# A change to a kernel

A Trainium2 kernel in Tile for eight cores. Each change is traced through the code before it is run; then its result is given, and at the end why.

## The inputs

From the reference program:

~~~python
D_MODEL = 1024
BATCH = 1
SEQ = 256
DEPTH = 1
HEAD_DIM = 64
ROT_DIM = HEAD_DIM // 4
ROPE_THETA = 500000.0
N_HEADS_A = 8
MOBA_BLOCK = 256
MOBA_TOPK = 3
MOBA_CHUNK = 64
DIL_PAIRS = ((128, 1), (512, 4), (2048, 16))
HEADS_PER_GROUP_B = 4
N_HEADS_B = HEADS_PER_GROUP_B * len(DIL_PAIRS)
WIDTH_A = N_HEADS_A * HEAD_DIM
WIDTH_B = N_HEADS_B * HEAD_DIM
WIDTH_B_OUT = HEADS_PER_GROUP_B * HEAD_DIM
IN_COLS = 3 * WIDTH_A + 3 * WIDTH_B + 2 * D_MODEL
N_EXPERTS = 32
TOP_K = 4
D_FF = D_MODEL
SWIGLU_LIMIT = 7.0
SWIGLU_ALPHA = 1.702
EXPERT_BLOCK = 128
NORM_EPS = 1e-5
kernel_name = "moba_dilated_gated_moe_hybrid"
_drawn_inputs = setup_float32
def setup_float32(seed: int = 0) -> dict:
    key = jax.random.key(0)
    ks = jax.random.split(key, 20)
    f32 = jnp.float32
    nrm = lambda k, shape, s: jax.random.normal(k, shape, f32) * s
    L, D, E, F = DEPTH, D_MODEL, N_EXPERTS, D_FF
    return {
        "x": nrm(ks[0], (BATCH, SEQ, D), 1.0),
        "ln_mix_g": 1.0 + nrm(ks[1], (L, D), 0.02),
        "w_in": nrm(ks[2], (L, D, IN_COLS), D ** -0.5),
        "b_gate_a": nrm(ks[3], (L, D), 0.02),
        "b_gate_b": nrm(ks[4], (L, D), 0.02),
        "w_o_a": nrm(ks[5], (L, WIDTH_A, D), WIDTH_A ** -0.5),
        "w_o_b": nrm(ks[6], (L, WIDTH_B_OUT, D), WIDTH_B_OUT ** -0.5),
        "w_out": nrm(ks[7], (L, D, D), D ** -0.5),
        "ln_ffn_g": 1.0 + nrm(ks[8], (L, D), 0.02),
        "w_router": nrm(ks[9], (L, D, E), D ** -0.5),
        "b_router": nrm(ks[10], (L, E), 0.01),
        "w_gate": nrm(ks[11], (L, E, D, F), D ** -0.5),
        "b_gate": nrm(ks[12], (L, E, F), 0.01),
        "w_up": nrm(ks[13], (L, E, D, F), D ** -0.5),
        "b_up": nrm(ks[14], (L, E, F), 0.01),
        "w_down": nrm(ks[15], (L, E, F, D), F ** -0.5),
        "b_down": nrm(ks[16], (L, E, D), 0.01),
        "ln_final_g": 1.0 + nrm(ks[17], (D,), 0.02),
    }
def setup_float32(seed=0):
    import zlib
    import numpy as np
    out = dict(_drawn_inputs(seed))
    spreads = {}
    factors = {'b_gate_a': 8.0,
     'b_gate_b': 21.472,
     'b_gate': 23.994,
     'b_up': 34.946,
     'b_down': 22.798,
     'ln_final_g': 23.799,
     'ln_mix_g': 2.675,
     'b_router': 3.093}
    for name, (base, spread) in spreads.items():
        noise = np.random.default_rng([zlib.crc32(name.encode()), seed]).standard_normal(out[name].shape)
        drawn = base * np.exp(spread * noise) if base else spread * noise
        out[name] = __import__('jax').numpy.asarray(drawn.astype(out[name].dtype))
    for name, factor in factors.items():
        out[name] = (out[name] * factor).astype(out[name].dtype)
    return out
def setup_inputs():
    return {k: jnp.asarray(v).astype(jnp.bfloat16) for k, v in setup_float32(0).items()}
~~~

## The kernel

This version passes the check below. Parts that the changes do not touch are left out, as marked.

~~~python
import numpy as np
import ml_dtypes
from concourse import mybir
import concourse.bass as bass
SH = ("core_a", "core_b", "hbm")
PAIR = ("core_a", "core_b")
ALL = [list(range(8))]
F32 = mybir.dt.float32
F16 = mybir.dt.float16
BF = mybir.dt.bfloat16
I32 = mybir.dt.int32
ALU = mybir.AluOpType
ACTF = mybir.ActivationFunctionType
AX = mybir.AxisListType
EPS = 1e-5
NEG = -1e30
NSLOT = 17
def input_shard_spec():
    return {
        "b_gate_a": (None, PAIR),
        "b_gate_b": (None, PAIR),
        "w_o_a": (None, None, PAIR),
        "w_o_b": (None, None, PAIR),
        "w_out": (None, PAIR, None),
        "w_gate": (None, SH, None, None),
        "b_gate": (None, SH, None),
        "w_up": (None, SH, None, None),
        "b_up": (None, SH, None),
        "w_down": (None, SH, None, None),
        "b_down": (None, SH, None),
    }
def _rope_table():
    inv = 500000.0 ** (-np.arange(8, dtype=np.float64) / 8)
    ang = np.arange(256)[None, :] * inv[:, None]
    C = np.ones((64, 256))
    S = np.zeros((64, 256))
    for j in range(8):
        C[j] = C[j + 8] = np.cos(ang[j])
        S[j] = -np.sin(ang[j])
        S[j + 8] = np.sin(ang[j])
    return np.concatenate([C, S], 1).astype(np.float16)
def kernel(tc, ins, outs):
# ... lines 43 to 46 left out
    with tc.sbuf_pool(name="wts", bufs=1) as wp, tc.sbuf_pool(name="sb", bufs=1) as sb, \
            tc.sbuf_pool(name="wk", bufs=2) as wk, tc.psum_pool(name="ps", bufs=8) as pp:
        def ps(shape, dt=F32):
            full = pp.tile([128, 512 if dt == F32 else 1024], dt, name="ps", tag="ps")
            n = int(np.prod(shape[1:]))
            v = full[0:shape[0], 0:n]
            if len(shape) == 3:
                v = v.rearrange("p (a b) -> p a b", a=shape[1])
            return v
        def slot(name, dt=BF):
            return wp.tile([128, 4096], dt, name=name, tag="w", bufs=NSLOT)
        def v2(ap, a):
            return ap.rearrange("p (a b) -> p a b", a=a)
        slA = slot("slA")
        slB = slot("slB", F16)
        winq = v2(slot("winq")[:], 8)
        wing = v2(slot("wing")[:, 0:2048], 8)
        send = slot("send", F16)[0:64].rearrange("p (h d u t) -> p h d u t", h=4, d=2, u=2)
        recv = slot("recv", F16)[0:64].rearrange("p (r u t) -> p r u t", r=8, u=2)
        slR = slot("slR", F16)[0:64].rearrange("p (u t) -> p u t", u=16)
        slG = slot("slG")
        slP = slot("slP", F16)
        slH = slot("slH")
        slO = slot("slO", F16)
        o_all = v2(slO[0:64, 0:3072], 8)
        slP6 = v2(slO[0:64, 0:1536], 6)
        x_sb = v2(slA[:, 0:2048], 2)
        sp.dma_start(out=x_sb, in_=ins["x"][0].rearrange("(t p) d -> p t d", p=128))
        vec = sb.tile([16, 128], BF, name="vec")
        vecg = sb.tile([4, 128], BF, name="vecg")
        warm = sb.tile([128, 1], F32, name="warm")
        dve.memset(warm[:], 0.0)
        act.dma_start(out=vec[0:8, :], in_=ins["ln_mix_g"][0].rearrange("(k p) -> k p", p=128))
        act.activation(out=warm[:], in_=warm[:], func=ACTF.Exp)
        act.dma_start(out=vec[8:16, :], in_=ins["ln_ffn_g"][0].rearrange("(k p) -> k p", p=128))
# ... lines 82 to 85 left out
        for hf in range(2):
# ... lines 87 to 91 left out
        rope = sb.tile([64, 512], F16, name="rope")
        sp.dma_start(out=rope[:], in_=rope_d[:, :])
        woa = v2(slH[0:64, 0:2048], 8)
        wob = v2(slH[0:64, 2048:3072], 4)
        sp.dma_start(out=woa, in_=ins["w_o_a"][0].rearrange("(h p) c -> p h c", p=64))
        sp.dma_start(out=wob, in_=ins["w_o_b"][0].rearrange("(h p) c -> p h c", p=64))
        wout = v2(sb.tile([128, 2048], BF, name="wout", tag="xT")[:], 2)
        sp.dma_start(out=wout, in_=ins["w_out"][0].rearrange("(i p) c -> p i c", p=128))
        xsh = sb.tile([128, 256], BF, name="xsh")
        for t in range(2):
            sp.dma_start(out=xsh[t * 64:(t + 1) * 64, :],
                         in_=ins["x"][0].rearrange("(n a) (c f) -> n (a c) f", a=16, c=4)
                         [bass.ds(pid + t * 8, 1)].rearrange("n q f -> q (n f)"))
        half = sb.tile([128, 2], F32, name="halfc")
        dve.memset(half[:], -0.5)
        onesf = sb.tile([128, 512], F16, name="onesf")
        dve.memset(onesf[:], 1.0)
        ones = onesf[:, 0:128]
        cst = sb.tile([128, 960], F16, name="cst")
# ... lines 111 to 115 left out
        identb = sb.tile([128, 128], BF, name="identb")
# ... lines 117 to 120 left out
        perm = sb.tile([64, 64], F16, name="perm")
# ... lines 122 to 129 left out
        def late_constants():
            pool.affine_select(out=maskA, in_=v2(zer, 2), pattern=[[128, 2], [-1, 256]], compare_op=ALU.is_ge, fill=NEG,
                               base=0, channel_multiplier=1)
            di = sb.tile([128, 256], I32, name="di", tag="G")
            dm = sb.tile([128, 256], I32, name="dm", tag="Cw")
# ... lines 135 to 153 left out
            pool.affine_select(out=s8, in_=s8, pattern=[[-1, 512]], compare_op=ALU.is_ge, fill=0.0, base=63,
                               channel_multiplier=64)
        def late_loads():
            pool.dma_start(out=wr[:], in_=ins["w_router"][0].rearrange("(k p) e -> p k e", p=128))
            pool.dma_start(out=br[:], in_=ins["b_router"][0:1, :].partition_broadcast(128).rearrange("p o e -> p (o e)")
                           if len(ins["b_router"][0:1, :].partition_broadcast(128).shape) == 3
                           else ins["b_router"][0:1, :].partition_broadcast(128))
            pool.dma_start(out=gf4[:], in_=ins["ln_final_g"][:].rearrange("(h c f) -> c h f", h=2, c=4))
            pool.dma_start(out=bgu[0:8, 0:4, :], in_=ins["b_gate"][0].rearrange("e (k p) -> k e p", p=128))
            pool.dma_start(out=bgu[0:8, 4:8, :], in_=ins["b_up"][0].rearrange("e (k p) -> k e p", p=128))
            pool.dma_start(out=bd[0:4, :], in_=ins["b_down"][0])
        wr = sb.tile([128, 8, 32], BF, name="wr")
        br = sb.tile([128, 32], BF, name="br")
        gf4 = sb.tile([4, 2, 128], BF, name="gf4")
        bgu = sb.tile([128, 8, 128], BF, name="bgu")
        bd = sb.tile([4, 1024], BF, name="bd")
        ss = sb.tile([128, 2], F32, name="ss")
        j0 = wk.tile([128, 1024], F16, name="junk", bufs=1)
        act.activation(out=j0[:], in_=x_sb[:, 0, :], func=ACTF.Square, accum_out=ss[:, 0:1])
        j1 = wk.tile([128, 1024], F16, name="junk2", bufs=1)
        dve.scalar_tensor_tensor(j1[:], x_sb[:, 1, :], 1.0, x_sb[:, 1, :], ALU.mult, ALU.mult, accum_out=ss[:, 1:2])
        ms = sb.tile([128, 2], F32, name="ms")
        dve.tensor_scalar(ms[:], ss[:], 1.0 / 1024, EPS, ALU.mult, ALU.add)
        rstd = sb.tile([128, 2], F32, name="rstd")
        pool.tensor_tensor(rstd[:], ms[:], half[:], ALU.pow)
        late_constants()
        late_loads()
        vps = ps([128, 16], BF)
        pe.transpose(vps, vec[0:16, :], identb[0:16, 0:16])
        vt = sb.tile([128, 20], F32, name="vt")
        dve.tensor_copy(vt[:, 0:16], vps)
        for t in range(2):
            dve.tensor_scalar(xs[:, t, :], x_sb[:, t, :], rstd[:, t:t + 1], None, ALU.mult)
        def transpose_all(src, dst, scale):
            for q in range(2):
                tp = ps([128, 1024], F16)
                for k in range(4):
                    for t in range(2):
                        pe.transpose(tp[:, k * 256 + t * 128:k * 256 + (t + 1) * 128], src(t, q * 4 + k), ident)
                for k in range(4):
                    kk = q * 4 + k
                    if scale is None:
                        if k % 2 == 0:
                            (act.copy if q else dve.tensor_copy)(dst[:, kk:kk + 2, :].rearrange("p a b -> p (a b)"),
                                                                tp[:, k * 256:(k + 2) * 256])
                    elif kk % 2 == 0:
                        dve.tensor_scalar(dst[:, kk, :], tp[:, k * 256:(k + 1) * 256], scale[:, kk:kk + 1], None, ALU.mult)
                    else:
                        act.activation(out=dst[:, kk, :], in_=tp[:, k * 256:(k + 1) * 256], func=ACTF.Copy,
                                       scale=scale[:, kk:kk + 1])
        transpose_all(lambda t, k: xs[:, t, k * 128:(k + 1) * 128], hT, vt[:, 0:8])
        pidv = dve.partition_id()
        par = pidv % 2
        for h in range(4):
            p_ = ps([64, 2, 256])
            for u in range(2):
                for k in range(8):
                    pe.matmul(p_[:, u, :], winq[:, k, u * 256 + h * 64:u * 256 + (h + 1) * 64], hT[:, k, :],
                              start=(k == 0), stop=(k == 7))
            act.copy(send[:, h, 0], p_)
            dve.tensor_copy(send[:, h, 1], p_)
        with tc.collective(replica_groups=ALL, shared_outs=[recv], sems=1) as cc:
            (sem,) = cc.sems
            n = cc.remote_dma_broadcast_einops(recv.rearrange("p r u t -> p r (u t)"),
                                               send.rearrange("p h d u t -> p (h d u t)"), remote_sem=sem,
                                               rearrange="R p (S f) -> S p R f")
            cc.wait_inc(sem, n, acquire=[recv])
        order = []
        for pr in range(2):
            for e in (2 * pr, 2 * pr + 1):
                for hf in range(2):
                    order += [("w_gate", e, hf), ("w_up", e, hf)]
            for hf in range(2):
                order += [("w_down", 2 * pr, hf), ("w_down", 2 * pr + 1, hf)]
        W = {}
        stream = []
        def pull(dst, src):
            d = sp.dma_start(out=dst, in_=src)
            if len(stream) >= 2:
                tc.add_manual_dep(d.ins, stream[-2].ins.name,
                                  mybir.DependencyInfo(mybir.DependencyClass.Sync, mybir.DependencyReason.DATA),
                                  reason="throttle")
            stream.append(d)
        def load_weights(n0, n1):
            for n, (nm, e, hf) in list(enumerate(order))[n0:n1]:
                wsrc = ins[nm][0, e].rearrange("(k p) f -> p k f", p=128)[:, :, hf * 512:(hf + 1) * 512]
                if n < len(order) - 1:
                    w = v2(slot("w")[:], 8)
                    pull(w, wsrc)
                    W[nm, e, hf] = [w[:, k, :] for k in range(8)]
                else:
                    W[nm, e, hf] = []
                    for q in range(2):
                        w = v2(slot("w")[:, 0:2048], 4)
                        pull(w, wsrc[:, q * 4:(q + 1) * 4, :])
                        W[nm, e, hf] += [w[:, k, :] for k in range(4)]
        load_weights(0, NSLOT - 11)
        fi = sb.tile([128, 16], F32, name="fi")
        dve.memset(fi[:], 0.0)
        dve.memset(fi[:, 0:1], 1.0)
        dve.memset(fi[:, 9:10], 1.0)
        flag = sb.tile([128, 3], F32, name="flag")
        dve.tensor_copy(flag[:, 0:1], fi[:, bass.ds(pidv, 1)])
        dve.tensor_copy(flag[:, 1:2], fi[:, bass.ds(par, 1)])
        dve.tensor_copy(flag[:, 2:3], fi[:, bass.ds(par + 8, 1)])
# ... lines 259 to 261 left out
        hbg = sb.tile([128, 4], F32, name="hbg")
        dve.tensor_scalar(hbg[:], gvp, 0.5, None, ALU.mult)
        hb2 = sb.tile([128, 2], F32, name="hb2")
# ... lines 265 to 269 left out
        tg = sb.tile([128, 2, 256], F32, name="tg")
# ... lines 271 to 274 left out
        wrg = sb.tile([128, 8, 32], F16, name="wrg")
        for k in range(8):
            pool.tensor_scalar(wrg[:, k, :], wr[:, k, :], vt[:, 8 + k:9 + k], None, ALU.mult)
        quad = sb.tile([128, 128], F32, name="quad")
        pool.affine_select(out=quad[:].rearrange("p (a b) -> p a b", b=4), in_=ones.rearrange("p (a b) -> p a b", b=4),
                           pattern=[[-4, 32], [0, 4]], compare_op=ALU.is_ge, fill=0.0, base=0, channel_multiplier=1)
        pool.affine_select(out=quad[:].rearrange("p (a b) -> p a b", b=4), in_=quad[:].rearrange("p (a b) -> p a b", b=4),
                           pattern=[[4, 32], [0, 4]], compare_op=ALU.is_ge, fill=0.0, base=3, channel_multiplier=-1)
        rep4 = sb.tile([4, 128], BF, name="rep4")
        dve.tensor_copy(rep4[:].rearrange("p (a b) -> p a b", b=4), ident[0:4, None, 0:4].broadcast_to([4, 32, 4]))
        qkA = slR[:, 0:2, :]
        dve.tensor_copy(qkA, recv[:, 0:2, bass.ds(par, 1), :].rearrange("p r u t -> p r (u t)"))
        vA = slR[:, 2, :]
        dve.tensor_copy(vA, recv[:, 2, bass.ds(par, 1), :].rearrange("p u t -> p (u t)"))
        flat = recv.rearrange("p r u t -> p (r u) t")
        C2 = rope[:, None, 0:256].broadcast_to([64, 2, 256])
        S2 = rope[:, None, 256:512].broadcast_to([64, 2, 256])
        def rope_of(raw, dst, t1, t2, sel=None):
            sw = ps([64, 2, 256])
            pe.matmul(sw, perm[:], raw, start=True, stop=True)
            dve.tensor_tensor(t1, raw, C2, ALU.mult)
            dve.tensor_tensor(t2, sw, S2, ALU.mult)
        qkr = sb.tile([64, 2, 256], F16, name="qkr")
        t1 = slR[:, 3:5, :]
        t2 = slR[:, 5:7, :]
        rope_of(qkA, qkr[:], t1, t2)
        dve.tensor_tensor(qkr[:], t1, t2, ALU.add)
        s1 = slR[:, 8:14, :]
        s2 = slP6
        for j in range(3):
            rope_of(flat[:, 6 + 2 * j:8 + 2 * j, :], s1[:, 2 * j:2 * j + 2, :], s1[:, 2 * j:2 * j + 2, :],
                    s2[:, 2 * j:2 * j + 2, :])
        qB = sb.tile([64, 3, 128], F16, name="qB")
        kB = sb.tile([64, 3, 256], F16, name="kB")
        dve.tensor_tensor(kB[:], s1[:, 3:6, :], s2[:, 3:6, :], ALU.add)
        dve.tensor_tensor(qB[:], s1[:, 0:3, bass.ds(par * 128, 128)], s2[:, 0:3, bass.ds(par * 128, 128)], ALU.add)
        dve.tensor_copy(maskB.rearrange("p (h x) -> p h x", h=1),
                        slG[:, 512:2048].rearrange("p (h x) -> p h x", h=2)[:, bass.ds(par, 1), :])
        sA = ps([128, 2, 256])
        pe.matmul(sA, identb[:], maskA, start=True, stop=False)
        for t in range(2):
            pe.matmul(sA[:, t, :], qkr[:, 0, t * 128:(t + 1) * 128], qkr[:, 1, :], start=False, stop=(t == 1))
        vtp = pp.tile([128, 1024], F16, name="ps", tag="ps")
        vv = vtp[:, 0:512].rearrange("p (t u d) -> p t u d", t=2, u=4)
# ... lines 319 to 322 left out
        V = sb.tile([128, 2, 4, 64], F16, name="V")
# ... lines 324 to 331 left out
        nm = sb.tile([128, 5], F32, name="nm")
        lsum = sb.tile([128, 4], F32, name="lsum")
        P = v2(slP[:, 0:1280], 5)
# ... lines 335 to 337 left out
        nb = sb.tile([128, 3], F32, name="nb")
# ... lines 339 to 345 left out
        nbx = sb.tile([128, 1], F32, name="nbx")
        dve.tensor_reduce(nbx[:], nm[:, 2:5], AX.X, ALU.max)
        dve.tensor_scalar(nb[:, 2:3], nbx[:], -0.125, None, ALU.mult)
        act.activation(out=P[:, 2:4, :], in_=sB0, func=ACTF.Exp, scale=0.125, bias=nb[:, 2:3], accum_out=lsum[:, 2:3])
        act.activation(out=P[:, 4, :], in_=sB1, func=ACTF.Exp, scale=0.125, bias=nb[:, 2:3], accum_out=lsum[:, 3:4])
        lr = sb.tile([128, 3], F32, name="lr")
        lB = sb.tile([128, 1], F32, name="lB")
        dve.reciprocal(lr[:, 0:2], lsum[:, 0:2])
        for t in range(2):
            dve.tensor_scalar(Pn[:, t, :], P[:, t, :], lr[:, t:t + 1], None, ALU.mult)
        tpA = ps([128, 2, 256], F16)
        for kt in range(2):
            for t in range(2):
# ... lines 359 to 368 left out
        oT = ps([64, 384])
        for kt in range(2):
            pe.matmul(oT[:, 0:256], V[:, kt, 0, :], PTa[:, kt, :], start=(kt == 0), stop=(kt == 1))
        for g in range(3):
            for kt in range(2):
                pe.matmul(oT[:, 256:384], V[:, kt, 1 + g, :], PTb[:, g * 2 + kt, :],
                          start=(g == 0 and kt == 0), stop=(g == 2 and kt == 1))
        o_my = sb.tile([64, 384], F16, name="o_my")
        act.copy(o_my[:], oT)
        with tc.collective(replica_groups=ALL, shared_outs=[o_all], sems=1) as cc:
            (sem,) = cc.sems
            n = cc.remote_dma_broadcast_einops(o_all, o_my[:], remote_sem=sem, repeat="R p f -> S p R f")
            cc.wait_inc(sem, n, acquire=[o_all])
        load_weights(NSLOT - 11, len(order))
        mp = ps([128, 2, 256])
        for i in range(2):
            cs = slice(i * 128, (i + 1) * 128)
            for c in range(8):
                pe.matmul(mp[:, i, :], woa[:, (c % 2) * 4 + c // 2, cs], o_all[:, c, 0:256], start=(c == 0), stop=False)
            for h in range(4):
                pe.matmul(mp[:, i, :], wob[:, h, cs], o_all[:, 2 * h:2 * h + 2, 256:384], start=False, stop=(h == 3))
        mixT = sb.tile([128, 2, 256], F16, name="mixT")
        dve.scalar_tensor_tensor(mixT[:], tg[:], 1.0, mp, ALU.add, ALU.mult)
        yx = sb.tile([128, 2, 1024], F16, name="yx", tag="A")
        rx = sb.tile([128, 8, 256], F16, name="rx", tag="B")
        for t in range(2):
            for hf in range(2):
                p_ = ps([128, 512])
                for i in range(2):
                    pe.matmul(p_, mixT[:, i, t * 128:(t + 1) * 128], wout[:, i, hf * 512:(hf + 1) * 512],
                              start=(i == 0), stop=(i == 1))
                if hf == 0:
                    act.activation(out=yx[:, t, 0:512], in_=p_, func=ACTF.Copy, scale=0.5)
                else:
                    dve.tensor_scalar(yx[:, t, 512:1024], p_, 0.5, None, ALU.mult)
        with tc.collective(replica_groups=ALL, shared_outs=[rx[:]], sems=1) as cc:
            (sem,) = cc.sems
            n = 0
            for t in range(2):
                n += cc.remote_dma_broadcast_einops(rx[t * 64:(t + 1) * 64], yx[:, t, :], remote_sem=sem,
                                                    rearrange="R (S a) (c f) -> S (a c) R f", sizes={"c": 4})
            cc.wait_inc(sem, n, acquire=[rx[:]])
        xps = ps([128, 256])
        pe.matmul(xps, identb[:], xsh[:], start=True, stop=False)
        for r in range(8):
            pe.matmul(xps, ident, rx[:, r, :], start=False, stop=(r == 7))
        x2m = sb.tile([128, 256], F16, name="x2m")
        act.copy(x2m[:], xps)
        x2 = sb.tile([128, 2, 1024], F16, name="x2")
        with tc.collective(replica_groups=ALL, shared_outs=[x2[:]], sems=1) as cc:
            (sem,) = cc.sems
            n = 0
            for t in range(2):
                n += cc.remote_dma_broadcast_einops(x2[:, t, :], x2m[t * 64:(t + 1) * 64, :], remote_sem=sem,
                                                    repeat="R (a c) f -> S (R a) (c f)", sizes={"c": 4})
            cc.wait_inc(sem, n, acquire=[x2[:]])
        x2T = sb.tile([128, 8, 256], F16, name="x2T", tag="xT")
        transpose_all(lambda t, k: x2[:, t, k * 128:(k + 1) * 128], x2T, None)
        ss2 = sb.tile([128, 2], F32, name="ss2")
        j2 = wk.tile([128, 1024], F16, name="junk", bufs=1)
        act.activation(out=j2[:], in_=x2[:, 0], func=ACTF.Square, accum_out=ss2[:, 0:1])
        j3 = wk.tile([128, 1024], F16, name="junk2", bufs=1)
        dve.scalar_tensor_tensor(j3[:], x2[:, 1], 1.0, x2[:, 1], ALU.mult, ALU.mult, accum_out=ss2[:, 1:2])
        ms2 = sb.tile([128, 2], F32, name="ms2")
        dve.tensor_scalar(ms2[:], ss2[:], 1.0 / 1024, EPS, ALU.mult, ALU.add)
        rstd2 = sb.tile([128, 2], F32, name="rstd2")
        pool.tensor_tensor(rstd2[:], ms2[:], half[:], ALU.pow)
        lp = ps([128, 2, 32])
        for t in range(2):
            for k in range(8):
                pe.matmul(lp[:, t, :], x2T[:, k, t * 128:(t + 1) * 128], wrg[:, k, :], start=(k == 0), stop=(k == 7))
        lg = sb.tile([128, 2, 32], F32, name="lg")
        top = sb.tile([128, 2, 8], F32, name="top")
        ntop = sb.tile([128, 2], F32, name="ntop")
        ex = sb.tile([128, 2, 32], F32, name="ex")
        msk = sb.tile([128, 2, 32], F16, name="msk")
        pm = sb.tile([128, 2, 32], F32, name="pm")
        lse = sb.tile([128, 2], F32, name="lse")
        rl = sb.tile([128, 2], F32, name="rl")
# ... lines 448 to 456 left out
        ml = sb.tile([128, 2, 4], F16, name="ml")
        dve.tensor_copy(ml[:], msk[:, :, bass.ds(pidv * 4, 4)])
        rp = ps([128, 2, 4])
        pe.matmul(rp[:, 0, :], upper, ml[:, 0, :], start=True, stop=True)
        pe.matmul(rp[:, 1, :], ones, ml[:, 0, :], start=True, stop=False)
        pe.matmul(rp[:, 1, :], upper, ml[:, 1, :], start=False, stop=True)
        big = sb.tile([128, 2, 4], F32, name="big")
        dve.tensor_scalar(big[:], ml[:], -10000.0, 10000.0, ALU.mult, ALU.add)
        rk = sb.tile([128, 2, 4], F32, name="rk")
        dve.tensor_tensor(rk[:], big[:], rp, ALU.add)
        O = sb.tile([128, 8, 64], F16, name="O")
        G = sb.tile([128, 2, 256], F16, name="G", tag="G")
        Cw = sb.tile([128, 8, 64], F16, name="Cw", tag="Cw")
        dve.tensor_tensor(O[:], iota[:, None, :].broadcast_to([128, 8, 64]),
# ... lines 471 to 474 left out
        xg = sb.tile([128, 8, 256], F16, name="xg")
# ... lines 476 to 483 left out
        aT = [None] * 4
        ysb = [None] * 2
        def gate_up(e):
            pgu = []
            for wi, nm_ in enumerate(("w_gate", "w_up")):
                p_ = ps([128, 512])
                pe.matmul(p_, bgu[0:8, wi * 4 + e, :], sel8[0:8, :], start=True, stop=False)
                pgu.append(p_)
            for hf in range(2):
                for wi, nm_ in enumerate(("w_gate", "w_up")):
                    for fb in range(4):
                        f = hf * 4 + fb
                        for k in range(8):
                            pe.matmul(pgu[wi][:, f * 64:(f + 1) * 64], W[nm_, e, hf][k][:, fb * 128:(fb + 1) * 128],
                                      xg[:, k, e * 64:(e + 1) * 64], start=False, stop=(f == 7 and k == 7))
            gh = mo[:, 0, :]
            dve.tensor_scalar(gh, pgu[0], 7.0, 0.5, ALU.min, ALU.mult)
            th = mo[:, 1, :]
            act.activation(out=th, in_=gh, func=ACTF.Tanh, scale=1.702)
            u = mo[:, 2, :]
            dve.tensor_scalar(u, pgu[1], 7.0, -7.0, ALU.min, ALU.max)
            sg = mo[:, 3, :]
            dve.scalar_tensor_tensor(sg, th, 1.0, gh, ALU.add, ALU.mult)
            a = wk.tile([128, 512], F16, name="a", bufs=4)
            dve.scalar_tensor_tensor(a[:], u, 1.0, sg, ALU.add, ALU.mult)
            aT[e] = a
        def down(pr, hf, y):
            p_ = ps([128, 512])
            for j in range(2):
                e = 2 * pr + j
                for k in range(8):
                    pe.matmul(p_[j * 64:(j + 1) * 64, :], aT[e][:, k * 64:(k + 1) * 64], W["w_down", e, hf][k],
                              start=(k == 0), stop=(k == 7))
            o = hf * 512
            act.copy(y[:, o:o + 256], p_[:, 0:256])
            dve.tensor_copy(y[:, o + 256:o + 512], p_[:, 256:512])
        mo = sb.tile([128, 4, 512], F32, name="mo")
        gate_up(0)
        for t in range(2):
            dve.scalar_tensor_tensor(pm[:, t, :], lg[:, t, :], top[:, t, 3:4], ex[:, t, :], ALU.is_ge, ALU.mult,
                                     accum_out=lse[:, t:t + 1])
        dve.reciprocal(rl[:], lse[:])
        pl = sb.tile([128, 2, 4], F32, name="pl")
# ... lines 527 to 530 left out
        for pr in range(2):
# ... lines 532 to 534 left out
        CT = sb.tile([128, 4, 128], F16, name="CT")
        act.copy(CT[:], cp)
        plh = sb.tile([128, 2, 4], F16, name="plh")
        dve.tensor_copy(plh[:], pl[:])
        pT = sb.tile([4, 2, 128], F16, name="pT")
# ... lines 540 to 544 left out
        ysb = [wk.tile([128, 1024], F16, name="y", bufs=2) for _ in range(2)]
        for hf in range(2):
# ... lines 547 to 550 left out
        for hf in range(2):
            for t in range(2):
# ... lines 553 to 555 left out
                pe.matmul(p_, pT[:, t, :], bd[:, cs], start=False, stop=False)
                pe.matmul(p_, CT[:, t, :], ysb[0][:, cs], start=False, stop=False)
                yp[t, hf] = p_
        gfp = ps([128, 256])
        pe.matmul(gfp, rep4[:], gf4[:].rearrange("c h f -> c (h f)"), start=True, stop=True)
        gfin = sb.tile([128, 256], F32, name="gfin")
        act.copy(gfin[:], gfp)
        yo = sb.tile([128, 2, 1024], F16, name="yo", tag="A")
        rc = [sb.tile([128, 8, 128], F16, name=f"rc{hf}", tag=("B" if hf == 0 else "B2")) for hf in range(2)]
        fp = ps([128, 2, 128])
        ss3 = sb.tile([128, 2], F32, name="ss3")
        j4 = wk.tile([128, 128], F32, name="junk3", bufs=1)
        tot = ps([128, 1])
        for hf in range(2):
            cs = slice(hf * 512, (hf + 1) * 512)
            down(1, hf, ysb[1])
            for q in range(2):
                for t in range(2):
                    c2 = slice(hf * 512 + q * 256, hf * 512 + (q + 1) * 256)
                    pe.matmul(yp[t, hf][:, q * 256:(q + 1) * 256], CT[:, 2 + t, :], ysb[1][:, c2], start=False,
                              stop=(q == 1))
            act.copy(yo[:, 0, cs], yp[0, hf])
            dve.tensor_copy(yo[:, 1, cs], yp[1, hf])
            with tc.collective(replica_groups=ALL, shared_outs=[rc[hf][:]], sems=1) as cc:
                (sem,) = cc.sems
                n = 0
                for t in range(2):
                    n += cc.remote_dma_broadcast_einops(rc[hf][t * 64:(t + 1) * 64], yo[:, t, cs], remote_sem=sem,
                                                        rearrange="R (S a) (c f) -> S (a c) R f", sizes={"c": 4})
                cc.wait_inc(sem, n, acquire=[rc[hf][:]])
            for r in range(8):
                pe.matmul(fp[:, hf, :], ident, rc[hf][:, r, :], start=(r == 0), stop=(r == 7))
            act.activation(out=j4[:], in_=fp[:, hf, :], func=ACTF.Square, accum_out=ss3[:, hf:hf + 1])
            pe.matmul(tot, quad[:], ss3[:, hf:hf + 1], start=(hf == 0), stop=(hf == 1))
        ms3 = sb.tile([128, 1], F32, name="ms3")
        dve.tensor_scalar(ms3[:], tot, 1.0 / 1024, EPS, ALU.mult, ALU.add)
        r3 = sb.tile([128, 1], F32, name="r3")
        pool.tensor_tensor(r3[:], ms3[:], half[:, 0:1], ALU.pow)
        fo = sb.tile([128, 256], BF, name="fo")
        fa = sb.tile([128, 2, 1024], BF, name="fa", tag="A")
        dve.scalar_tensor_tensor(fo[:], fp.rearrange("p h f -> p (h f)"), r3[:], gfin[:], ALU.mult, ALU.mult)
        for t in range(2):
            with tc.collective(replica_groups=ALL, shared_outs=[fa[:, t, :]], sems=1) as cc:
                (sem,) = cc.sems
                n = 0
                for hf in range(2):
                    n += cc.remote_dma_broadcast_einops(fa[:, t, hf * 512:(hf + 1) * 512],
                                                        fo[t * 64:(t + 1) * 64, hf * 128:(hf + 1) * 128], remote_sem=sem,
                                                        repeat="R (a c) f -> S (R a) (c f)", sizes={"c": 4})
                cc.wait_inc(sem, n, acquire=[fa[:, t, :]])
            (sp if t == 0 else act).dma_start(out=out[0, t * 128:(t + 1) * 128, :], in_=fa[:, t, :])
~~~

## The check

Each version is built for the chip and then run in the instruction-level simulator with its race detector on. The run must end, and the outputs must be finite and agree with the reference within bounds. A version can fail by a data race, a semaphore race, a deadlock, NaN or inf, wrong values, a read of memory that it has not written, or a refusal by the build. The simulator fills memory that was never written with NaN and refuses most reads of bytes that still belong to an earlier tile. Tile gives a tile its slot at its first write; tiles of one tag take their slots in the order in which the code first writes them, while other ready work may be reordered; a deadlock over slots is found when the kernel is built.

## Change 1, to the kernel above

~~~diff
--- before.py
+++ after.py
@@ -14,7 +14,8 @@
 AX = mybir.AxisListType
 EPS = 1e-5
 NEG = -1e30
-NSLOT = 17
+NSLOT = 20
+NEARLY = NSLOT - 15
 def input_shard_spec():
     return {
         "b_gate_a": (None, PAIR),
@@ -64,12 +65,19 @@
         send = slot("send", F16)[0:64].rearrange("p (h d u t) -> p h d u t", h=4, d=2, u=2)
         recv = slot("recv", F16)[0:64].rearrange("p (r u t) -> p r u t", r=8, u=2)
         slR = slot("slR", F16)[0:64].rearrange("p (u t) -> p u t", u=16)
+        slS = slot("slS", F16)[0:64].rearrange("p (u t) -> p u t", u=16)
         slG = slot("slG")
         slP = slot("slP", F16)
         slH = slot("slH")
         slO = slot("slO", F16)
         o_all = v2(slO[0:64, 0:3072], 8)
-        slP6 = v2(slO[0:64, 0:1536], 6)
+        slP6 = slS[:, 0:6, :]
+        slW = slot("slW")
+        slX = slot("slX", F16)
+        yx = v2(slX[:, 0:2048], 2)
+        rx = v2(slX[:, 2048:4096], 8)
+        slT = slot("slT", F16)
+        x2 = sb.tile([128, 2, 1024], F16, name="x2")
         x_sb = v2(slA[:, 0:2048], 2)
         sp.dma_start(out=x_sb, in_=ins["x"][0].rearrange("(t p) d -> p t d", p=128))
         vec = sb.tile([16, 128], BF, name="vec")
@@ -95,7 +103,7 @@
         wob = v2(slH[0:64, 2048:3072], 4)
         sp.dma_start(out=woa, in_=ins["w_o_a"][0].rearrange("(h p) c -> p h c", p=64))
         sp.dma_start(out=wob, in_=ins["w_o_b"][0].rearrange("(h p) c -> p h c", p=64))
-        wout = v2(sb.tile([128, 2048], BF, name="wout", tag="xT")[:], 2)
+        wout = v2(slW[:, 0:2048], 2)
         sp.dma_start(out=wout, in_=ins["w_out"][0].rearrange("(i p) c -> p i c", p=128))
         xsh = sb.tile([128, 256], BF, name="xsh")
         for t in range(2):
@@ -167,11 +175,16 @@
         gf4 = sb.tile([4, 2, 128], BF, name="gf4")
         bgu = sb.tile([128, 8, 128], BF, name="bgu")
         bd = sb.tile([4, 1024], BF, name="bd")
+        def warm_pe(n):
+            d = ps([128, 512])
+            for _ in range(n):
+                pe.matmul(d, ones, onesf[:], start=True, stop=True)
+        chain = tc.collective(replica_groups=ALL, shared_outs=[recv, o_all, rx, x2[:]], sems=4)
+        chain_cc = chain.__enter__()
+        warm_pe(12)
         ss = sb.tile([128, 2], F32, name="ss")
-        j0 = wk.tile([128, 1024], F16, name="junk", bufs=1)
-        act.activation(out=j0[:], in_=x_sb[:, 0, :], func=ACTF.Square, accum_out=ss[:, 0:1])
-        j1 = wk.tile([128, 1024], F16, name="junk2", bufs=1)
-        dve.scalar_tensor_tensor(j1[:], x_sb[:, 1, :], 1.0, x_sb[:, 1, :], ALU.mult, ALU.mult, accum_out=ss[:, 1:2])
+        act.activation(out=slX[:, 0:1024], in_=x_sb[:, 0, :], func=ACTF.Square, accum_out=ss[:, 0:1])
+        dve.scalar_tensor_tensor(slX[:, 1024:2048], x_sb[:, 1, :], 1.0, x_sb[:, 1, :], ALU.mult, ALU.mult, accum_out=ss[:, 1:2])
         ms = sb.tile([128, 2], F32, name="ms")
         dve.tensor_scalar(ms[:], ss[:], 1.0 / 1024, EPS, ALU.mult, ALU.add)
         rstd = sb.tile([128, 2], F32, name="rstd")
@@ -212,12 +225,12 @@
                               start=(k == 0), stop=(k == 7))
             act.copy(send[:, h, 0], p_)
             dve.tensor_copy(send[:, h, 1], p_)
-        with tc.collective(replica_groups=ALL, shared_outs=[recv], sems=1) as cc:
-            (sem,) = cc.sems
-            n = cc.remote_dma_broadcast_einops(recv.rearrange("p r u t -> p r (u t)"),
+        cc = chain_cc
+        sem = cc.sems[0]
+        n = cc.remote_dma_broadcast_einops(recv.rearrange("p r u t -> p r (u t)"),
                                                send.rearrange("p h d u t -> p (h d u t)"), remote_sem=sem,
                                                rearrange="R p (S f) -> S p R f")
-            cc.wait_inc(sem, n, acquire=[recv])
+        cc.wait_inc(sem, n, acquire=[recv])
         order = []
         for pr in range(2):
             for e in (2 * pr, 2 * pr + 1):
@@ -247,7 +260,7 @@
                         w = v2(slot("w")[:, 0:2048], 4)
                         pull(w, wsrc[:, q * 4:(q + 1) * 4, :])
                         W[nm, e, hf] += [w[:, k, :] for k in range(4)]
-        load_weights(0, NSLOT - 11)
+        load_weights(0, NEARLY)
         fi = sb.tile([128, 16], F32, name="fi")
         dve.memset(fi[:], 0.0)
         dve.memset(fi[:, 0:1], 1.0)
@@ -282,6 +295,7 @@
                            pattern=[[4, 32], [0, 4]], compare_op=ALU.is_ge, fill=0.0, base=3, channel_multiplier=-1)
         rep4 = sb.tile([4, 128], BF, name="rep4")
         dve.tensor_copy(rep4[:].rearrange("p (a b) -> p a b", b=4), ident[0:4, None, 0:4].broadcast_to([4, 32, 4]))
+        warm_pe(14)
         qkA = slR[:, 0:2, :]
         dve.tensor_copy(qkA, recv[:, 0:2, bass.ds(par, 1), :].rearrange("p r u t -> p r (u t)"))
         vA = slR[:, 2, :]
@@ -348,6 +362,7 @@
         dve.tensor_scalar(nb[:, 2:3], nbx[:], -0.125, None, ALU.mult)
         act.activation(out=P[:, 2:4, :], in_=sB0, func=ACTF.Exp, scale=0.125, bias=nb[:, 2:3], accum_out=lsum[:, 2:3])
         act.activation(out=P[:, 4, :], in_=sB1, func=ACTF.Exp, scale=0.125, bias=nb[:, 2:3], accum_out=lsum[:, 3:4])
+        warm_pe(10)
         lr = sb.tile([128, 3], F32, name="lr")
         lB = sb.tile([128, 1], F32, name="lB")
         dve.reciprocal(lr[:, 0:2], lsum[:, 0:2])
@@ -375,11 +390,10 @@
                           start=(g == 0 and kt == 0), stop=(g == 2 and kt == 1))
         o_my = sb.tile([64, 384], F16, name="o_my")
         act.copy(o_my[:], oT)
-        with tc.collective(replica_groups=ALL, shared_outs=[o_all], sems=1) as cc:
-            (sem,) = cc.sems
-            n = cc.remote_dma_broadcast_einops(o_all, o_my[:], remote_sem=sem, repeat="R p f -> S p R f")
-            cc.wait_inc(sem, n, acquire=[o_all])
-        load_weights(NSLOT - 11, len(order))
+        sem = cc.sems[1]
+        n = cc.remote_dma_broadcast_einops(o_all, o_my[:], remote_sem=sem, repeat="R p f -> S p R f")
+        cc.wait_inc(sem, n, acquire=[o_all])
+        warm_pe(16)
         mp = ps([128, 2, 256])
         for i in range(2):
             cs = slice(i * 128, (i + 1) * 128)
@@ -389,8 +403,6 @@
                 pe.matmul(mp[:, i, :], wob[:, h, cs], o_all[:, 2 * h:2 * h + 2, 256:384], start=False, stop=(h == 3))
         mixT = sb.tile([128, 2, 256], F16, name="mixT")
         dve.scalar_tensor_tensor(mixT[:], tg[:], 1.0, mp, ALU.add, ALU.mult)
-        yx = sb.tile([128, 2, 1024], F16, name="yx", tag="A")
-        rx = sb.tile([128, 8, 256], F16, name="rx", tag="B")
         for t in range(2):
             for hf in range(2):
                 p_ = ps([128, 512])
@@ -401,42 +413,42 @@
                     act.activation(out=yx[:, t, 0:512], in_=p_, func=ACTF.Copy, scale=0.5)
                 else:
                     dve.tensor_scalar(yx[:, t, 512:1024], p_, 0.5, None, ALU.mult)
-        with tc.collective(replica_groups=ALL, shared_outs=[rx[:]], sems=1) as cc:
-            (sem,) = cc.sems
-            n = 0
-            for t in range(2):
-                n += cc.remote_dma_broadcast_einops(rx[t * 64:(t + 1) * 64], yx[:, t, :], remote_sem=sem,
+        sem = cc.sems[2]
+        n = 0
+        for t in range(2):
+            n += cc.remote_dma_broadcast_einops(rx[t * 64:(t + 1) * 64], yx[:, t, :], remote_sem=sem,
                                                     rearrange="R (S a) (c f) -> S (a c) R f", sizes={"c": 4})
-            cc.wait_inc(sem, n, acquire=[rx[:]])
+        cc.wait_inc(sem, n, acquire=[rx])
+        warm_pe(14)
         xps = ps([128, 256])
         pe.matmul(xps, identb[:], xsh[:], start=True, stop=False)
         for r in range(8):
             pe.matmul(xps, ident, rx[:, r, :], start=False, stop=(r == 7))
         x2m = sb.tile([128, 256], F16, name="x2m")
         act.copy(x2m[:], xps)
-        x2 = sb.tile([128, 2, 1024], F16, name="x2")
-        with tc.collective(replica_groups=ALL, shared_outs=[x2[:]], sems=1) as cc:
-            (sem,) = cc.sems
-            n = 0
-            for t in range(2):
-                n += cc.remote_dma_broadcast_einops(x2[:, t, :], x2m[t * 64:(t + 1) * 64, :], remote_sem=sem,
+        sem = cc.sems[3]
+        n = 0
+        for t in range(2):
+            n += cc.remote_dma_broadcast_einops(x2[:, t, :], x2m[t * 64:(t + 1) * 64, :], remote_sem=sem,
                                                     repeat="R (a c) f -> S (R a) (c f)", sizes={"c": 4})
-            cc.wait_inc(sem, n, acquire=[x2[:]])
-        x2T = sb.tile([128, 8, 256], F16, name="x2T", tag="xT")
+        cc.wait_inc(sem, n, acquire=[x2[:]])
+        chain.__exit__(None, None, None)
+        warm_pe(25)
+        x2T = v2(slT[:, 0:2048], 8)
         transpose_all(lambda t, k: x2[:, t, k * 128:(k + 1) * 128], x2T, None)
         ss2 = sb.tile([128, 2], F32, name="ss2")
-        j2 = wk.tile([128, 1024], F16, name="junk", bufs=1)
-        act.activation(out=j2[:], in_=x2[:, 0], func=ACTF.Square, accum_out=ss2[:, 0:1])
-        j3 = wk.tile([128, 1024], F16, name="junk2", bufs=1)
-        dve.scalar_tensor_tensor(j3[:], x2[:, 1], 1.0, x2[:, 1], ALU.mult, ALU.mult, accum_out=ss2[:, 1:2])
+        act.activation(out=slT[:, 2048:3072], in_=x2[:, 0], func=ACTF.Square, accum_out=ss2[:, 0:1])
+        dve.scalar_tensor_tensor(slT[:, 3072:4096], x2[:, 1], 1.0, x2[:, 1], ALU.mult, ALU.mult, accum_out=ss2[:, 1:2])
         ms2 = sb.tile([128, 2], F32, name="ms2")
         dve.tensor_scalar(ms2[:], ss2[:], 1.0 / 1024, EPS, ALU.mult, ALU.add)
         rstd2 = sb.tile([128, 2], F32, name="rstd2")
         pool.tensor_tensor(rstd2[:], ms2[:], half[:], ALU.pow)
+        load_weights(NEARLY, len(order))
         lp = ps([128, 2, 32])
         for t in range(2):
             for k in range(8):
                 pe.matmul(lp[:, t, :], x2T[:, k, t * 128:(t + 1) * 128], wrg[:, k, :], start=(k == 0), stop=(k == 7))
+        warm_pe(6)
         lg = sb.tile([128, 2, 32], F32, name="lg")
         top = sb.tile([128, 2, 8], F32, name="top")
         ntop = sb.tile([128, 2], F32, name="ntop")
@@ -464,6 +476,7 @@
         dve.tensor_scalar(big[:], ml[:], -10000.0, 10000.0, ALU.mult, ALU.add)
         rk = sb.tile([128, 2, 4], F32, name="rk")
         dve.tensor_tensor(rk[:], big[:], rp, ALU.add)
+        warm_pe(4)
         O = sb.tile([128, 8, 64], F16, name="O")
         G = sb.tile([128, 2, 256], F16, name="G", tag="G")
         Cw = sb.tile([128, 8, 64], F16, name="Cw", tag="Cw")
@@ -507,16 +520,20 @@
             a = wk.tile([128, 512], F16, name="a", bufs=4)
             dve.scalar_tensor_tensor(a[:], u, 1.0, sg, ALU.add, ALU.mult)
             aT[e] = a
-        def down(pr, hf, y):
-            p_ = ps([128, 512])
-            for j in range(2):
-                e = 2 * pr + j
-                for k in range(8):
-                    pe.matmul(p_[j * 64:(j + 1) * 64, :], aT[e][:, k * 64:(k + 1) * 64], W["w_down", e, hf][k],
-                              start=(k == 0), stop=(k == 7))
+        def down_mm(p_, pr, hf, j, ks):
+            for k in ks:
+                pe.matmul(p_[j * 64:(j + 1) * 64, :], aT[2 * pr + j][:, k * 64:(k + 1) * 64], W["w_down", 2 * pr + j, hf][k],
+                          start=(k == 0), stop=(k == 7))
+        def down_out(p_, hf, y):
             o = hf * 512
             act.copy(y[:, o:o + 256], p_[:, 0:256])
             dve.tensor_copy(y[:, o + 256:o + 512], p_[:, 256:512])
+        def down(pr, hf, y):
+            p_ = ps([128, 512])
+            for k in range(8):
+                for j in range(2):
+                    down_mm(p_, pr, hf, j, [k])
+            down_out(p_, hf, y)
         mo = sb.tile([128, 4, 512], F32, name="mo")
         gate_up(0)
         for t in range(2):
@@ -560,15 +577,15 @@
         pe.matmul(gfp, rep4[:], gf4[:].rearrange("c h f -> c (h f)"), start=True, stop=True)
         gfin = sb.tile([128, 256], F32, name="gfin")
         act.copy(gfin[:], gfp)
-        yo = sb.tile([128, 2, 1024], F16, name="yo", tag="A")
-        rc = [sb.tile([128, 8, 128], F16, name=f"rc{hf}", tag=("B" if hf == 0 else "B2")) for hf in range(2)]
+        slY = slot("slY", F16)
+        yo = v2(slY[:, 0:2048], 2)
+        rc = [v2(slY[:, 2048 + hf * 1024:3072 + hf * 1024], 8) for hf in range(2)]
         fp = ps([128, 2, 128])
         ss3 = sb.tile([128, 2], F32, name="ss3")
         j4 = wk.tile([128, 128], F32, name="junk3", bufs=1)
         tot = ps([128, 1])
-        for hf in range(2):
+        def combine(hf):
             cs = slice(hf * 512, (hf + 1) * 512)
-            down(1, hf, ysb[1])
             for q in range(2):
                 for t in range(2):
                     c2 = slice(hf * 512 + q * 256, hf * 512 + (q + 1) * 256)
@@ -576,31 +593,42 @@
                               stop=(q == 1))
             act.copy(yo[:, 0, cs], yp[0, hf])
             dve.tensor_copy(yo[:, 1, cs], yp[1, hf])
-            with tc.collective(replica_groups=ALL, shared_outs=[rc[hf][:]], sems=1) as cc:
-                (sem,) = cc.sems
-                n = 0
-                for t in range(2):
-                    n += cc.remote_dma_broadcast_einops(rc[hf][t * 64:(t + 1) * 64], yo[:, t, cs], remote_sem=sem,
-                                                        rearrange="R (S a) (c f) -> S (a c) R f", sizes={"c": 4})
-                cc.wait_inc(sem, n, acquire=[rc[hf][:]])
+            n = 0
+            for t in range(2):
+                n += cc.remote_dma_broadcast_einops(rc[hf][t * 64:(t + 1) * 64], yo[:, t, cs], remote_sem=cc.sems[hf],
+                                                    rearrange="R (S a) (c f) -> S (a c) R f", sizes={"c": 4})
+            cc.wait_inc(cc.sems[hf], n, acquire=[rc[hf]])
+        def reduce(hf):
             for r in range(8):
                 pe.matmul(fp[:, hf, :], ident, rc[hf][:, r, :], start=(r == 0), stop=(r == 7))
             act.activation(out=j4[:], in_=fp[:, hf, :], func=ACTF.Square, accum_out=ss3[:, hf:hf + 1])
             pe.matmul(tot, quad[:], ss3[:, hf:hf + 1], start=(hf == 0), stop=(hf == 1))
+        fo = sb.tile([128, 256], BF, name="fo")
+        fa = v2(slot("slF")[:, 0:2048], 2)
+        tail = tc.collective(replica_groups=ALL, shared_outs=[rc[0], rc[1], fa[:, 0, :], fa[:, 1, :]], sems=4)
+        cc = tail.__enter__()
+        down(1, 0, ysb[1])
+        combine(0)
+        pd = ps([128, 512])
+        down_mm(pd, 1, 1, 0, range(8))
+        reduce(0)
+        down_mm(pd, 1, 1, 1, range(8))
+        down_out(pd, 1, ysb[1])
+        combine(1)
+        warm_pe(8)
+        reduce(1)
         ms3 = sb.tile([128, 1], F32, name="ms3")
         dve.tensor_scalar(ms3[:], tot, 1.0 / 1024, EPS, ALU.mult, ALU.add)
         r3 = sb.tile([128, 1], F32, name="r3")
         pool.tensor_tensor(r3[:], ms3[:], half[:, 0:1], ALU.pow)
-        fo = sb.tile([128, 256], BF, name="fo")
-        fa = sb.tile([128, 2, 1024], BF, name="fa", tag="A")
         dve.scalar_tensor_tensor(fo[:], fp.rearrange("p h f -> p (h f)"), r3[:], gfin[:], ALU.mult, ALU.mult)
         for t in range(2):
-            with tc.collective(replica_groups=ALL, shared_outs=[fa[:, t, :]], sems=1) as cc:
-                (sem,) = cc.sems
-                n = 0
-                for hf in range(2):
-                    n += cc.remote_dma_broadcast_einops(fa[:, t, hf * 512:(hf + 1) * 512],
-                                                        fo[t * 64:(t + 1) * 64, hf * 128:(hf + 1) * 128], remote_sem=sem,
-                                                        repeat="R (a c) f -> S (R a) (c f)", sizes={"c": 4})
-                cc.wait_inc(sem, n, acquire=[fa[:, t, :]])
+            n = 0
+            for hf in range(2):
+                n += cc.remote_dma_broadcast_einops(fa[:, t, hf * 512:(hf + 1) * 512],
+                                                    fo[t * 64:(t + 1) * 64, hf * 128:(hf + 1) * 128],
+                                                    remote_sem=cc.sems[2 + t],
+                                                    repeat="R (a c) f -> S (R a) (c f)", sizes={"c": 4})
+            cc.wait_inc(cc.sems[2 + t], n, acquire=[fa[:, t, :]])
             (sp if t == 0 else act).dma_start(out=out[0, t * 128:(t + 1) * 128, :], in_=fa[:, t, :])
+        tail.__exit__(None, None, None)
~~~

### Trace

1. The diff, hunk by hunk.
- `NSLOT` goes from 17 to 20 and `NEARLY = NSLOT - 15` = 5 is new.
- New tag "w" slots are `slS`, `slW`, `slX`, `slT`. `slP6` moves from `slO` to `slS`, `yx`/`rx` to `slX`, and `x2` is created earlier.
- `wout` leaves tag "xT" for `slW`.
- `warm_pe` is added, one collective `chain` with 4 semaphores opens early, and the square junk goes into `slX`.
- `recv`, `o_all`, `rx`, `x2` exchanges use `cc.sems[0..3]`. `x2T` and its junk go into `slT`.
- The second `load_weights` moves after `rstd2`.
- `down` is split, with its k loop outside j.
- `yo`/`rc` go into `slY` and `fa` into `slF`. A collective `tail` with 4 semaphores replaces four collectives.

2. Slot count. The scratch slots are slA, slB, winq, wing, send, recv, slR, slS, slG, slP, slH, slO, slW, slX, slT, which is 15. Early weights add 5, so 20 tiles meet 20 slots, and nothing up to `slT` waits.
- `order` has 24 entries, and the last is split in two, so there are 25 weight tiles and 20 remain. Entries 5 to 18 can take the 14 scratch slots other than `slT`.
- Entry 19 can take `slT`, whose last printed readers are the `lp` matmuls. The final 5 tiles take the slots of e0's four weights and e1's first gate, freed by `gate_up(0)` and `gate_up(1)`.
- Do those gates need anything behind them in the stream? `gate_up(1)` needs entries 4 to 7, already loaded. The cycle does not form. `slY` and `slF` then take slots of e1 or pair 0, whose readers precede the tail.

3. `chain` announces its outputs early. Could a peer's write then land on local scratch?
- `rx` is `slX[:, 2048:4096]`. The junk writes cover 0:1024 and 1024:2048, so they touch `yx` only.
- `o_all` is in `slO`. Its former scratch use was `slP6`, and `slP6 = slS[:, 0:6, :]` now removes that overlap. `x2` has its own tile. Uses of `slO` in the omitted attention lines cannot be read.

4. Semaphores: sems 0, 1, 2, 3 of `chain` each carry one exchange. In `tail`, 0 and 1 serve `rc[0]`, `rc[1]`, and 2 and 3 serve the two halves of `fa`. For `rx`, `n` sums both t before one wait, so no printed wait can be met by another exchange's increments.

5. New operands and first writers. `ones` and `onesf` are written by `dve.memset(onesf[:], 1.0)`, before the first `warm_pe`. Each `warm_pe` matmul writes 512 fp32 columns, one bank, with `start=True`; nobody reads it.
- `slT[:, 2048:4096]` is written only as junk, apart from `x2T` in columns 0:2048.
- `slS[:, 0:6, :]` is 6×256 = 1536 columns, and `s2` writes every pair (0:2, 2:4, 4:6) before the sums read them.

6. Accumulation in `down`: j = 0 owns partitions 0–63 and j = 1 owns 64–127 of the same bank, with both groups open together. Does the second `start` clear the first group's bits? The Trainium skill's PSUM page puts the cleared region at one bank times the 32-partition quadrants written. The quadrants here are 0–1 and 2–3, hence disjoint.
- `fp[:, 1, :]` starting in the bank of `fp[:, 0, :]` clears bits but leaves finished data in place.
- `tot` opens with hf = 0 and adds hf = 1.

7. PSUM slots in the tail. `yp` holds 4, `p_` of `down(1, 0)` a fifth. After `combine(0)`, `pd`, `fp`, `tot`, two live `yp` tiles and one `warm_pe` tile make 6 of 8. There is room.

8. SBUF space. Bytes per partition removed: xT 4096, A 4096, B 4096, B2 2048, junk 2048, junk2 2048, together 18432. Added: 3 × 8192 = 24576. Growth is 6144, enough to make a full sum necessary.
- "w" slots: 20 × 8192 = 163840.
- vec 256, vecg 256, rope 1024, xsh 512, onesf 1024, cst 1920, identb 256, perm 128, G 1024, Cw 1024: 7424.
- wr 512, br 64, gf4 512, bgu 2048, bd 2048: 5184, running 12608.
- tg 2048, wrg 512, quad 512, rep4 256, qkr 1024, qB 768, kB 1536, V 1024: 7680, running 20288.
- o_my 768, mixT 1024, x2m 512, x2 4096: 6400, running 26688.
- lg 256, top 64, ex 256, msk 128, pm 256, O 1024, xg 4096, mo 8192: 14272, running 40960.
- CT 1024, pT 512, gfin 1024, fo 512: 3072, running 44032.
- wk: a 4 × 1024, y 2 × 2048, junk3 512: 8704, running 52736.

9. Total: 163840 + 52736 = 216576 bytes, before the few dozen small statistics tiles and anything in omitted lines. Tiles with fewer partitions still reserve their bytes on all partitions.
- The Trainium skill's SBUF page gives 224 KiB active less 16 KiB of DMA-descriptor scratch, about 208 KiB or 212992 bytes. The sum exceeds that by 3584 bytes.
- Does the same sum contradict the passing version? It gives 17 × 8192 + 52736 + 18432 = 210432, which is about 2,400 below the limit and leaves room for the small tiles. The growth of 6144 is more than that remainder.

10. Could sharing lower the sum? Distinct names without a common `tag=` are distinct tags, each with its own slots. The printed sharing, G with `di` and Cw with `dm`, is already counted once. Only a scratch carve-out below 16 KiB would let the version fit, and no printed line sets one.

11. Weighing. Slots, semaphores, PSUM regions and first writes all close on printed lines. The riskiest runtime access is a peer's early write into `slX`, closed by the column split at 2048. The space sum is the one fault found. It would be met at build time on every schedule, so the forecast is a refusal for lack of SBUF. The remaining doubt is the allocator's exact usable size.

Verdict before the run: the build refuses it (chance of passing: 35 in 100).

### Result

The version was refused by the build.

~~~text
ValueError: Not enough space for pool "wk" with 8.5 kb per partition, max_allocated=0 in MemoryType.SB. There was 3.8125 kb per partition left
Pool allocated at kernel.py:57
~~~

## Trying a fix

Step 9 of the trace found this fault. The message puts pool "wk" at 8.5 kb with 3.8125 kb left, so 4.6875 kb are missing. `NSLOT = 20` sets it off. A repair must free that much; one 8 kb slot suffices, leaving every new buffer and exchange in place.

~~~diff
--- before.py
+++ after.py
@@ -15,5 +15,5 @@
 EPS = 1e-5
 NEG = -1e30
-NSLOT = 20
+NSLOT = 19
 NEARLY = NSLOT - 15
 def input_shard_spec():
~~~

Space left before "wk" becomes 11.8125 kb, above 8.5. `NEARLY` falls to 4, so 15 scratch slots and 4 early weights fill 19. Of 21 later weight tiles, 15 reuse scratch and 6 wait for gates 0 and 1, whose weights are loaded earlier; `slY` and `slF` follow. The remaining risk is a hidden fault: an overlap of the early announced `slO` in left-out lines, or a scratch view living longer than printed. Chance of passing: 68 in 100.

The patched version passed the check.

The run confirms that one 8192-byte slot less makes all pools fit, and that the exchanges and slot reuse, which the refused version could not reach, satisfy the check with 19 slots; the patched version was not run on a chip. The patch cures the fault. It gives up one "w" slot and one early weight load, `NEARLY` 4 instead of 5. Columns 1536:4096 of `slS`, unused in printed lines, were another place to find space.

## Why change 1 failed

Rule, from the message: a pool must fit in the SBUF left per partition once the pools before it, here `wts` and `sb`, are taken. The passing kernel was protected by slack: the change grows the total by 6144 bytes and the version is 4800 short, so 6144 − 4800 = 1344 bytes had been free.

On a chip. The build refuses this version, so no program exists and nothing reaches a chip.

The trace in hindsight. Steps 8 and 9 decided it, by adding up the pools; the recount gives the same 52736, 216576 and growth of 6144. With about 212,800 usable bytes, 3904 left puts `wts` and `sb` at about 208,900, against 207872 counted, so roughly 1,000 bytes of small tiles and left-out lines explain the gap. The passing kernel's printed remainder of about 2,400 less those roughly 1,000 is about the 1344 of slack. Step 3 rested partly on left-out attention lines for `slO`. The refused version never ran, so steps 2 to 7 went untested there; the patched version ran clean, with 19 slots and 4 early weights in place of the counts in step 2.

To carry over. When a change adds tiles or slots, even where it retires other tags in exchange, add up bytes per partition over every pool and compare the net growth with the slack that the passing kernel had left.
